# A change to a kernel

A Trainium2 kernel in Tile. Each change is traced through the code before it is run; then its result is given, and at the end why.

## The inputs

From the reference program:

~~~python
D_MODEL = 1024
BATCH = 1
SEQ = 512
DEPTH = 1
HEAD_DIM = 64
N_HEADS_A = 8
N_KV_A = 2
GROUP_A = N_HEADS_A // N_KV_A
N_HEADS_B = 8
WINDOW = 128
WIN_BLOCK = 128
T5_BUCKETS = 32
T5_MAX_DIST = 128
GRID_W = 64
NA_ROWS = 8
NA_COLS = 16
PEER_HEADS = 8
PEER_KEYS = 128
N_EXPERTS = PEER_KEYS * PEER_KEYS
PEER_QDIM = 256
PEER_HALF = PEER_QDIM // 2
PEER_TOPK = 16
PEER_CHUNK = 128
EPS = 1e-6
NEG = -1e30
W_QA = N_HEADS_A * HEAD_DIM
W_KVA = N_KV_A * HEAD_DIM
W_B = N_HEADS_B * HEAD_DIM
D_MIX = W_QA + W_B
D_IN = W_QA + 2 * W_KVA + 3 * W_B
IN_SPLITS = [W_QA, W_QA + W_KVA, W_QA + 2 * W_KVA, W_QA + 2 * W_KVA + W_B, W_QA + 2 * W_KVA + 2 * W_B]
A_Q_HEADS = 8
A_KV_HEADS = 2
A_GROUP = A_Q_HEADS // A_KV_HEADS
B_HEADS = 4
B_V_DIM = 2 * HEAD_DIM
A_Q = A_Q_HEADS * HEAD_DIM
A_KV = A_KV_HEADS * HEAD_DIM
B_QK = B_HEADS * 2 * HEAD_DIM
B_V = B_HEADS * B_V_DIM
MIX_WIDTH = A_Q + B_V
IN_WIDTH = A_Q + 2 * A_KV + 2 * B_QK + B_V
D_FF = 4 * D_MODEL
ROPE_THETA = 10000.0
def setup_inputs(seed=0):
    out = dict(first_inputs(seed))
    for name, value in second_inputs(seed + 1).items():
        if name != "x":
            out[name + "_2"] = value
    return out
def setup_inputs(seed=0):
    import zlib
    import numpy as np
    out = dict(_drawn_inputs(seed))
    spreads = {}
    factors = {'norm1_g': 4.501,
     'sink_a': 8.0,
     'out_norm_a': 4.168,
     'out_norm_b': 4.125,
     'a_q_norm_g_2': 8.0,
     'a_k_norm_g_2': 8.0,
     'b_q_norm_g_2': 5.29,
     'b_k_norm_g_2': 7.051,
     'lambda_q1_2': 5.926,
     'lambda_k1_2': 4.593,
     'lambda_q2_2': 4.564,
     'lambda_k2_2': 8.0}
    for name, (base, spread) in spreads.items():
        noise = np.random.default_rng([zlib.crc32(name.encode()), seed]).standard_normal(out[name].shape)
        drawn = base * np.exp(spread * noise) if base else spread * noise
        out[name] = __import__('jax').numpy.asarray(drawn.astype(out[name].dtype))
    for name, factor in factors.items():
        out[name] = (out[name] * factor).astype(out[name].dtype)
    return out
~~~

## The kernel

This version passes the check below. Parts that the changes do not touch are left out, as marked.

~~~python
from contextlib import ExitStack, contextmanager, nullcontext
import numpy as np
import concourse.bass as bass
import concourse.tile as tile
from concourse import mybir
F32 = mybir.dt.float32
F32R = mybir.dt.float32r
F16 = mybir.dt.float16
U32 = mybir.dt.uint32
I32 = mybir.dt.int32
AF = mybir.ActivationFunctionType
ALU = mybir.AluOpType
AX = mybir.AxisListType
PSUM = bass.MemoryType.PSUM
P = 128
T = 512
D = 1024
KD = 8
EPS = 1e-6
NEG = -1e30
ROWS, COLS = 8, 64
NCH = 128
GRP = 8
NPRE = 44
EARLY = 0
AT = 1
def _groups():
    pre, fresh = [list(range(*r, 2)) for r in ((0, NPRE), (NPRE, NCH))]
    ngrp, out = NCH // GRP, []
    for g in range(ngrp):
        n = 1 if g == 0 else (len(pre) + ngrp - g - 1) // (ngrp - g)
        pairs = [pre.pop(0) for _ in range(n)]
        pairs += [fresh.pop(0) for _ in range(GRP // 2 - n)]
        out.append([c + j for c in pairs for j in range(2)])
    assert not pre and not fresh
    return out
GROUPS = _groups()
RSQRT_SEED = float(0x5F3759DF)
BOFF = [0, 2, 5, 8, 10]
GSC = 2.0 ** 15
KORD = (0, 1, 4, 5, 2, 6, 7, 3)
BAND = [(0, 2), (0, 3), (1, 4), (2, 4)]
VEC_COLS = {
# ... lines 44 to 47 left out
NVEC = 105
def build(tc, a, out, stop=None, tap=None):
    nc = tc.nc
    PE, V, S, G = nc.tensor, nc.vector, nc.scalar, nc.gpsimd
# ... lines 52 to 54 left out
    def nm(s):
        cnt[0] += 1
        return f"{s}_{cnt[0]}"
    def taps(name, ap):
        if tap and name in tap:
            st(tap[name], ap)
    def f(ap):
        return ap.bitcast(F32)
    def bc(ap, axis, shape):
        return ap.unsqueeze(axis).broadcast_to(shape)
    with (
        tc.tile_pool(name="const", bufs=1) as cp,
        tc.tile_pool(name="act", bufs=1) as actp,
        tc.tile_pool(name="w", bufs=1) as wp,
        tc.tile_pool(name="ps", bufs=2, space=PSUM) as pp,
        tc.tile_pool(name="dr", bufs=1, space=bass.MemoryType.DRAM) as dp,
    ):
        phase = [None]
        PSB = {"mm": 2, "S": 3, "T": 2, "O": 1}
        def psum(tag="mm"):
            return pp.tile([P, T], F32, name=nm("p" + tag), tag=tag, bufs=PSB[tag])
        TB = {"sq": 3, "nt": 2, "ot": 2, "g": 2, "acc": 2}
        pools = {}
        def scoped(key, **kw):
            es = ExitStack()
            pools[key] = es.enter_context(tc.tile_pool(name=nm(key), **kw))
            return es
        def big(name="g"):
            tag = name if name in TB else "g"
            return pools["tmp"].tile([P, T], F32, name=nm(name), tag=tag, bufs=TB[tag])
        def small(name, n=4):
            return cp.tile([P, n], F32, name=nm(name), tag=f"sm{n}", bufs=4 if n == 16 else 12)
        def tmp(name, shape=(P, T), dt=F32, bufs=2):
            return phase[0].tile(list(shape), dt, name=nm(name), tag=name, bufs=bufs)
        ident = cp.tile([P, P], F32, name="ident")
        ones = cp.tile([P, P], F32, name="ones")
        vec = cp.tile([P, NVEC], F32, name="vec")
        ada = cp.tile([P, 48], F32, name="ada")
        rrs = cp.tile([P, T], F32, name="rrs")
        xt = cp.tile([P, KD, T], F32, name="xt")
        ah = actp.tile([P, KD, T], F32R, name="ah")
        al = actp.tile([P, KD, T], F32R, name="al")
        def vcol(name):
            o, n = VEC_COLS[name]
            return vec[:, o:o + n]
        def rawtile():
            return wp.tile([P, 1024], F32, name=nm("wr"), tag="wr", bufs=3)
        def wtile():
            return wp.tile([P, 1024], F32R, name=nm("w"), tag="w", bufs=6)
        def load_split(src, dst=None):
            raw = rawtile()
            hi, lo = dst or (wtile(), wtile())
            ld(raw, src)
            S.copy(hi, raw)
            G.tensor_tensor(lo, raw, f(hi), op=ALU.subtract)
            return hi, lo
        def mm3(ps, wh, wl, xh, xl, first, last):
            PE.matmul(ps, wh, xh, start=first, stop=False)
            PE.matmul(ps, wh, xl, start=False, stop=False)
            PE.matmul(ps, wl, xh, start=False, stop=last)
        firsts = []
        def start(srcs, ws=None, ks=range(KD)):
            ps, done = [], []
            ws = ws or [load_split(s) for s in srcs]
            def go(order=range(KD), tail=False):
                if not ps:
                    ps.extend(psum(t) for t in ("mm", "mm", "S", "O")[:len(ws)])
                n = len(done)
                last = n + len(order) == KD
                steps = [(k, j) for k in order[:-2 if tail else None] for j in range(len(ws))]
                if tail:
                    steps += [(k, j) for j in range(len(ws)) for k in order[-2:]]
                for k, j in steps:
                    (hi, lo), c = ws[j], slice(k * P, (k + 1) * P)
                    mm3(ps[j], hi[:, c], lo[:, c], ah[:, ks[k]], al[:, ks[k]],
                        not n and k == order[0], last and k == order[-1])
                done.extend(order)
                if len(done) == KD:
                    firsts.extend(ps)
            go.ws, go.ps = ws, ps
            return go
        def linear_t(src, tag="mm", queued=True, ks=range(KD), dst=None):
            if firsts and queued:
                return firsts.pop(0)
            hi, lo = load_split(src, dst)
            ps = psum(tag)
            for k in range(KD):
                c = slice(k * P, (k + 1) * P)
                mm3(ps, hi[:, c], lo[:, c], ah[:, ks[k]], al[:, ks[k]], k == 0, k == KD - 1)
            return ps
        def to_rows(ps, factor=None):
            sb = big("cp")
            if factor is None:
                S.copy(sb, ps)
            else:
                V.tensor_tensor(sb, ps, factor, op=ALU.mult)
            pr = psum("mm")
            for t in range(4):
                PE.transpose(pr[:, t * P:(t + 1) * P], sb[:, t * P:(t + 1) * P], ident)
            return pr
        def rsqrt(y, v, scale, src=None):
            V.tensor_scalar(v, v if src is None else src, scale, EPS, op0=ALU.mult, op1=ALU.add)
            newton(y, v)
        def newton(y, v):
            V.tensor_scalar(y.bitcast(I32), v.bitcast(I32), 1, None, op0=ALU.logical_shift_right)
            V.tensor_scalar(y.bitcast(I32), y.bitcast(I32), -1.0, RSQRT_SEED, op0=ALU.mult, op1=ALU.add)
            t = small("nr", max(8, v.shape[1]))[:, :v.shape[1]]
            for _ in range(3):
                V.scalar_tensor_tensor(t, y, -0.5, y, op0=ALU.mult, op1=ALU.mult)
                V.tensor_tensor(t, t, v, op=ALU.mult)
                V.scalar_tensor_tensor(y, t, 1.5, y, op0=ALU.add, op1=ALU.mult)
        class Sums:
            def __init__(self, n, acc=None, tile=None, scale=None, eng=G, apart=1):
                self.apart, self.last = min(n - 1, apart), []
                self.n, self.i, self.acc = n, 0, acc or (lambda: big("acc"))
                self.tile = tile or (lambda: big("sq"))
                self.scale, self.eng = scale, eng
            def add(self, x):
                kw = {} if self.scale is None else {"scale": self.scale[:, self.i:self.i + 1]}
                if self.i == 0:
                    self.acc = self.acc()
                sq = self.acc if self.i == 0 else self.tile()
                S.activation(sq, x, AF.Square, **kw)
                self.i += 1
                if self.i > self.n - self.apart:
                    self.last.append(sq)
                elif self.i > 1:
                    self.eng.tensor_tensor(self.acc, sq, self.acc, op=ALU.add)
            def columns(self, parts=None):
                parts = parts or [self.acc] + self.last
                ps = psum("T")
                for t in range(4):
                    for j, p in enumerate(parts):
                        PE.matmul(ps[:, t * P:(t + 1) * P], p[:, t * P:(t + 1) * P], ones,
                                  start=j == 0, stop=j == len(parts) - 1)
                return ps.rearrange("p (t n) -> p t n", t=4)[:, :, 0]
        def spread(y):
            dg = big("dg")
            ps = psum("T")
            for t in range(4):
                c = slice(t * P, (t + 1) * P)
                V.tensor_scalar(dg[:, c], ident, y[:, t:t + 1], None, op0=ALU.mult)
                PE.matmul(ps[:, c], ones, dg[:, c], start=True, stop=True)
            return ps
        def token_rstd(sums, dim):
            v, y = small("v"), small("y")
            rsqrt(y, v, 1.0 / dim, sums.columns())
            return y
        def late_rstd(sums, dim):
            v, y, c = small("v"), small("y"), sums.columns([sums.acc])
            V.tensor_scalar(v, c, 1.0 / dim, EPS, op0=ALU.mult, op1=ALU.add)
            V.scalar_tensor_tensor(v, sums.columns(sums.last), 1.0 / dim, v, op0=ALU.mult, op1=ALU.add)
            newton(y, v)
            return y
        def rstd_of(sums, dim):
            return spread(token_rstd(sums, dim))
        def rstd(tiles, dim):
            sums = Sums(len(tiles))
            for x in tiles:
                sums.add(x)
            return rstd_of(sums, dim)
        def split_to(k, src, bias=None, pool=False):
            if bias is None:
                S.copy(ah[:, k], src)
                (G if pool else V).tensor_tensor(al[:, k], src, f(ah[:, k]), op=ALU.subtract)
            elif pool:
                S.activation(src, src, AF.Identity, bias=bias)
                S.copy(ah[:, k], src)
                G.tensor_tensor(al[:, k], src, f(ah[:, k]), op=ALU.subtract)
            else:
                S.activation(ah[:, k], src, AF.Identity, bias=bias)
                V.scalar_tensor_tensor(al[:, k], src, bias, f(ah[:, k]), op0=ALU.add, op1=ALU.subtract)
        def scaled_to_act(k, gcol, pool=True, j=0):
            if k % 2 and pool:
                t = big("sc")
                S.activation(t, xt[:, k], AF.Copy, scale=gcol[:, k - j:k - j + 1])
                split_to(k, t, None, True)
            else:
                S.activation(ah[:, k], xt[:, k], AF.Copy, scale=gcol[:, k - j:k - j + 1])
                V.scalar_tensor_tensor(al[:, k], xt[:, k], gcol[:, k - j:k - j + 1], f(ah[:, k]),
                                       op0=ALU.mult, op1=ALU.subtract)
        def norm_k(k, gcol, rr, shift=None):
            t = big("nt")
            V.scalar_tensor_tensor(t, xt[:, k], gcol[:, k:k + 1], rr, op0=ALU.mult, op1=ALU.mult)
            split_to(k, t, None if shift is None else shift[:, k:k + 1], k % 2 == 1)
        def norm_to_act(gcol, rr, shift=None):
            for k in range(KD):
                norm_k(k, gcol, rr, shift)
        def unperm(ap):
            return ap.rearrange("p (c r) -> p r c", r=ROWS)
        def plain(ap):
            return ap
        def evac_q(pool, ps_rows, view, scale):
            qs = pool.tile([P, T], F32R, name=nm("qs"), tag="qs", bufs=4)
            src = view(ps_rows)
            o = lambda ap: ap.rearrange("p (r c) -> p r c", r=ROWS) if view is unperm else ap
            S.activation(o(qs[0:64]), src, AF.Copy, scale=scale)
            V.scalar_tensor_tensor(o(qs[64:128]), src, scale, o(f(qs[0:64])), op0=ALU.mult, op1=ALU.subtract)
            return qs
        def evac_k(pool, ps_rows, view, tag="ks", bufs=8):
            k1 = pool.tile([P, T], F32R, name=nm("k1"), tag=tag, bufs=bufs)
            k2 = pool.tile([P, T], F32R, name=nm("k2"), tag=tag, bufs=bufs)
            src = view(ps_rows)
            o = lambda ap: ap.rearrange("p (r c) -> p r c", r=ROWS) if view is unperm else ap
            S.copy(o(k1[0:64]), src)
            V.tensor_tensor(o(k1[64:128]), src, o(f(k1[0:64])), op=ALU.subtract)
            S.copy(k2[64:128], f(k1[0:64]))
            V.tensor_copy(k2[0:64], f(k1[64:128]))
            return k1, k2
        def split_v(vst, ps):
            src = ps.rearrange("p (t h d) -> p t h d", t=4, d=64)
            S.copy(vst[:, :, :, 0], src)
            V.tensor_tensor(vst[:, :, :, 1], src, f(vst[:, :, :, 0]), op=ALU.subtract)
        def diag(col):
            d = phase[0].tile([P, P], F32, name=nm("diag"), tag="diag", bufs=4)
            G.tensor_tensor(d, ident, col.broadcast_to([P, P]), op=ALU.mult)
            return d
        def pv_out(po, dst, perm):
            t = big("ot")[0:64]
            S.copy(t, po[64:128])
            i0, i1 = po[0:64], t
            if perm:
                i0 = i0.rearrange("p (r c) -> p r c", r=ROWS)
                i1 = i1.rearrange("p (r c) -> p r c", r=ROWS)
                dst = unperm(dst)
            V.tensor_tensor(dst, i0, i1, op=ALU.add)
        def load_half(src, hf):
            raw, w = rawtile(), wtile()
            c = slice(T * hf, T * hf + T)
            ld(raw[:, :T], src[:, c])
            S.copy(w[:, :T], raw[:, :T])
            G.tensor_tensor(w[:, T:], raw[:, :T], f(w[:, :T]), op=ALU.subtract)
            return w
        def half_mm(ps, w, ks, i, first=True, last=True):
            c, k = slice(i * P, (i + 1) * P), ks[i]
            mm3(ps, w[:, c], w[:, T:][:, c], ah[:, k], al[:, k], first and i == 0, last and i == 3)
        def park(n, w, ks, xsrc, gate=None, tag="mm"):
            ps = psum(tag)
# ... lines 293 to 295 left out
            ld(x, xsrc[:, n])
            if gate is None:
                S.copy(xt[:, n], ps)
                G.tensor_tensor(x, x, vcol("final_g")[:, n:n + 1].broadcast_to([P, T]), op=ALU.mult)
# ... lines 300 to 302 left out
            G.tensor_tensor(xt[:, n], xt[:, n], x, op=ALU.add)
        def residual(order, src, xsrc, gate=None, acc=None, r=None, each=None, tags={}, parked={}, ks=range(KD)):
            for i, n in enumerate(order):
                if n in parked:
                    x, ps = xt[:, n], parked[n]()
                else:
                    ps = linear_t(src[n], tags.get(n, "mm"), True, ks)
                    x = big("xr")
                    ld(x, xsrc[:, n])
                if gate is None:
                    if n not in parked:
                        V.scalar_tensor_tensor(x, x, vcol("final_g")[:, n:n + 1], r, op0=ALU.mult, op1=ALU.mult)
                    ins = V.tensor_tensor(xt[:, n], ps, x, op=ALU.add)
                else:
                    ins = V.scalar_tensor_tensor(xt[:, n], ps, gate[:, n:n + 1], x, op0=ALU.mult, op1=ALU.add)
                if acc is not None:
                    acc.add(xt[:, n])
                if each is not None:
                    with tc.issue_after(ins.ins):
                        each(i)
        V.memset(ones, 1.0)
# ... lines 324 to 327 left out
        def ada_unit(jt, raw, silu, pool=False):
            ld(raw, a["w_ada"][jt])
            if pool:
                G.tensor_tensor(raw, raw, silu, op=ALU.mult)
                S.activation(raw, raw, AF.Copy, accum_out=ada[:, jt:jt + 1])
            else:
                V.tensor_tensor_reduce(raw, raw, silu, scale=1.0, scalar=0.0, op0=ALU.mult, op1=ALU.add,
                                       accum_out=ada[:, jt:jt + 1])
        def ada_bias(cols):
            V.tensor_tensor(ada[:, cols], ada[:, cols], vcol("b_ada")[:, cols], op=ALU.add)
        tmp_scope = scoped("tmp", bufs=2)
        with tc.tile_pool(name="b1", bufs=1) as bp:
            phase[0] = bp
            ca = bp.tile([P, D], F32, name="ca")
            ld(ca, a["c"])
            S.activation(ca, ca, AF.Silu)
            cd = dp.tile([P, D], F32, name="cd")
            st(cd, ca)
            pt = [[bp.tile([P, 2, 3, 256], F32R, name=f"pt{i}{j}") for j in "hl"] for i in range(2)]
            vsb = bp.tile([P, 4, 8, 2, 64], F32R, name="vsb")
            def spare(n):
                return bp.tile([P, 10 * P], F32, name=nm("ar"), tag=("s", "bb")[n % 2], bufs=2)[:, :D]
# ... lines 350 to 357 left out
            gm = cp.tile([P, 8], F32, name="gm1")
            ws = []
            WHEN = {0: (4,), 1: (5,), 2: (0,), 3: (1,), 4: (14,), 5: (15,)}
            def spare_w(i):
                return [p_.rearrange("p a b q -> p (a b q)")[:, :D] for p_ in pt[i]]
            for k in range(KD):
                for j in range(2):
                    ada_unit(k + 8 * j, spare(j), ca, j == 0 and k % 2 == 1)
                for n in WHEN.get(k, ()):
                    j = len(ws)
                    dst = None if j < 3 else (wv[:, :D], wv[:, D:2 * D]) if j == 3 else spare_w(j - 4)
                    ws.append(load_split(w1[n], dst))
# ... lines 370 to 373 left out
            at = [k for k in range(KD) for _ in WHEN.get(k, ())]
            for ps_tag in ("S", "S", "S", "O", "mm", "mm")[:len(ws)]:
                firsts.append(psum(ps_tag))
            for _, k, j in sorted((max(2 * k, 2 * at[j] + 1), k, j) for k in range(KD) for j in range(len(ws))):
                c = slice(k * P, (k + 1) * P)
                mm3(firsts[j], ws[j][0][:, c], ws[j][1][:, c], ah[:, k], al[:, k], k == 0, k == KD - 1)
# ... lines 380 to 387 left out
            def soft(qs, kk, bias, sink):
                mx, den, rd = small("mx"), small("den"), small("rd")
                pss = [psum("S") for _ in range(3)]
                st_ = bp.tile([P, 10 * P], F32, name=nm("s"), tag="s", bufs=2)
                sl = []
                for qt in range(4):
# ... lines 394 to 402 left out
                    sl.append(s)
                if sink is None:
                    V.tensor_scalar(mx, mx, -1.0, None, op0=ALU.mult)
                else:
                    V.tensor_scalar(mx, mx, sink, -1.0, op0=ALU.max, op1=ALU.mult)
                for qt in range(4):
                    S.activation(sl[qt], sl[qt], AF.Exp, bias=mx[:, qt:qt + 1], accum_out=den[:, qt:qt + 1])
                if sink is not None:
                    es = small("es")
                    S.activation(es, mx, AF.Exp, bias=sink)
# ... lines 413 to 446 left out
            vsa = bp.tile([P, 4, 2, 2, 64], F32R, name="vsa")
            split_v(vsa, vtp)
            def proj_a(i):
                qps = linear_t(w1[i])
                qss = [evac_q(bp, qps[64 * j:64 * j + 64], unperm, 0.125) for j in range(2)]
                return [(0, i, j, qss[j], ks[(2 * i + j) // 4]) for j in range(2)]
            NV = len(ws) - 4
            def values(i):
                split_v(vsb[:, :, 2 * i:2 * i + 2], to_rows(linear_t(w1[14 + i])))
            def proj_b(i):
                if i >= NV:
                    values(i)
                qps = linear_t(w1[6 + i])
                qss = [evac_q(bp, qps[64 * j:64 * j + 64], plain, 0.125) for j in range(2)]
                kps = linear_t(w1[10 + i])
                kss = [evac_k(bp, kps[64 * j:64 * j + 64], plain) for j in range(2)]
                return [(1, i, j, qss[j], kss[j]) for j in range(2)]
            def front(hd):
                kind, i, j, qs, kk = hd
                h = 2 * i + j
                if kind == 0:
                    bt = bp.tile([P, 3 * P], F32, name=nm("ba"), tag="ba", bufs=2)
                    ld(bt, a["bias_a"][h])
                    return soft(qs, kk, lambda qt: bt[:, (BAND[qt][0] - qt + 1) * P:(BAND[qt][1] - qt + 1) * P],
                                vcol("sink_a")[:, h:h + 1])
                bt = bp.tile([P, 10 * P], F32, name=nm("bb"), tag="bb", bufs=2)
                ld(bt, a["bias_b"][h])
                return soft(qs, kk, lambda qt: bt[:, BOFF[qt] * P:BOFF[qt + 1] * P], None)
            def back(hd, sm):
                kind, i, j, _, _ = hd
                h = 2 * i + j
                vst = (lambda kt: vsb[:, kt, h]) if kind else (lambda kt: vsa[:, kt, h // 4])
                mix(sm, vst, pt[h % 2], o[64 * j:64 * j + 64, 4 * kind + i], kind == 0)
                if j == 1:
                    (acc_a, acc_b)[kind].add(o[:, 4 * kind + i])
                ada_unit(16 + i + 4 * kind if j else late.pop(0), rawtile(), ca)
            def out_norm(y, g0, gn):
                rr = spread(y)
                for k in range(4):
                    t = big("nt")
                    V.scalar_tensor_tensor(t, o[:, g0 + k], vcol(gn)[:, k:k + 1], rr, op0=ALU.mult, op1=ALU.mult)
                    split_to(g0 + k, t, None, k % 2 == 1)
            wo = a["w_out"]
            acc_a, acc_b = Sums(4), Sums(4)
            late = list(range(24, 40))
            order = [(proj_a, 0), (proj_a, 1), (proj_b, 0), (proj_a, 2), (proj_b, 1), (proj_a, 3), (proj_b, 2), (proj_b, 3)]
            heads = []
            prev = None
            nxt = order[0][0](order[0][1])
            for pi in range(8):
                cur = nxt
                for j, hd in enumerate(cur):
                    if pi == 7 and j == 0:
                        ada_bias(slice(16, 20))
                        ws = [load_half(wo[n], 0) for n in range(4)]
                        out_norm(ya, 0, "out_norm_a")
                    sm = front(hd)
                    if j == 0 and pi + 1 < 8:
                        nxt = order[pi + 1][0](order[pi + 1][1])
                        for i in range(NV if pi == 0 else 0):
                            values(i)
                    if pi == 6 and j == 1:
                        ya = token_rstd(acc_a, 512)
                    if pi == 7:
                        for n in (2 * j, 2 * j + 1):
                            park(n, ws[n], range(4), a["x"], gate1)
                    if prev is not None:
                        back(*prev)
                    prev = (hd, sm)
            full = {}
            def first_half(n, tag):
                full[n] = ps, w = psum(tag), load_half(wo[n], 0)
                for i in range(4):
                    half_mm(ps, w, range(4), i, True, False)
            def other_half(ps, w, ks, alone):
                for i in range(4):
                    half_mm(ps, w, ks, i, alone)
                return ps
# ... lines 525 to 549 left out
            def raw_half(n):
                u = big("cp")
                V.tensor_tensor(u, parts[n][0], rrs, op=ALU.mult)
                return u
# ... lines 554 to 556 left out
            def ada_pair(n):
                for j in range(2):
                    if late:
                        ada_unit(late.pop(0), spare(j), ca)
# ... lines 561 to 566 left out
        gm = cp.tile([P, 8], F32, name="gm2")
# ... lines 568 to 572 left out
        gd = dp.tile([16, P, NCH * 32], F32, name="gd")
        zd = dp.tile([NPRE, P, T], F32, name="zd")
        z_scope = scoped("z", bufs=1)
        def ztile():
            return pools["z"].tile([P, T], F32, name=nm("z"), tag="z", bufs=3)
        def sumtile():
            return pools["x"].tile([P, T], F32, name=nm("s"), tag="s", bufs=3)
        def xtile():
            return pools["x"].tile([P, 1024], F32R, name=nm("wx"), tag="wx", bufs=5)
        tmats = {}
        def fast_scopes():
            t_scope, x_scope = scoped("t", bufs=1), scoped("x", bufs=1)
            for n in "hl":
                tmats[n] = pools["t"].tile([P, 4, 4, 256], F32R, name=nm("t" + n), tag="t" + n)
            return t_scope, x_scope
        def t_operands(k):
            th, tl = tmats["h"], tmats["l"]
            b1, b2 = sumtile(), sumtile()
            t4 = f(xtile()).rearrange("p (i t) -> p i t", i=4)
            V.tensor_tensor(b1, f(ah[:, k]), f(al[:, k]), op=ALU.add)
            V.tensor_tensor(b2, f(ah[:, k + 4]), f(al[:, k + 4]), op=ALU.add)
            V.tensor_tensor(t4[:, 0], b1[:, 256:], b1[:, :256], op=ALU.subtract)
            V.tensor_tensor(t4[:, 1], b2[:, 256:], t4[:, 0], op=ALU.subtract)
            V.tensor_tensor(t4[:, 2], b2[:, 256:], b1[:, 256:], op=ALU.subtract)
            V.tensor_tensor(t4[:, 3], t4[:, 1], b2[:, :256], op=ALU.subtract)
            S.copy(th[:, k], t4)
            V.tensor_tensor(tl[:, k], t4, f(th[:, k]), op=ALU.subtract)
        def fast_pair(src, c, act, out):
            r0, r1 = rawtile(), f(xtile())
            ld(r0, src[c])
            ld(r1, src[c + 1])
            half = lambda t, i: t[:, 512 * i:512 * i + 512].rearrange("p (a b) -> p a b", a=2)
            a11, a12, a21, a22 = half(r0, 0), half(r0, 1), half(r1, 0), half(r1, 1)
            s1, s2, s4, s3 = [sumtile().rearrange("p (a b) -> p a b", a=2) for _ in range(4)]
            bmat = lambda kh, tj: [(t[:, 4 * kh:4 * kh + 4, 256 * tj:256 * tj + 256]) for t in (ah, al)]
            tmat = lambda i: [t[:, :, i - 1] for t in (tmats["h"], tmats["l"])]
            lft, rgt = slice(0, 256), slice(256, 512)
            def product(a, b, ps, w, eng=G):
                wv = w.rearrange("p (i a b) -> p i a b", i=2, a=2)
                hi, lo = wv[:, 0], wv[:, 1]
                S.copy(hi, a)
                eng.tensor_tensor(lo, a, f(hi), op=ALU.subtract)
                for k in range(4):
                    wh, wl = w[:, k * P:(k + 1) * P], w[:, 512 + k * P:512 + (k + 1) * P]
                    PE.matmul(ps, wh, b[0][:, k], start=k == 0, stop=False)
                    PE.matmul(ps, wh, b[1][:, k], start=False, stop=False)
                    PE.matmul(ps, wl, b[0][:, k], start=False, stop=k == 3)
            V.tensor_tensor(s1, a21, a22, op=ALU.add)
            V.tensor_tensor(s2, s1, a11, op=ALU.subtract)
            p16 = psum("T")
            product(a11, bmat(0, 0), p16[:, lft], wtile())
            V.tensor_tensor(s4, a12, s2, op=ALU.subtract)
            V.tensor_tensor(s3, a11, a21, op=ALU.subtract)
            product(s2, tmat(2), p16[:, rgt], xtile())
            q = pools["z"].tile([P, 3, 256], F32, name=nm("q"), tag="q", bufs=1)
            u2 = pools["z"].tile([P, 256], F32, name=nm("u2"), tag="u2", bufs=1)
            S.copy(q[:, 0], p16[:, lft])
            V.tensor_tensor(u2, q[:, 0], p16[:, rgt], op=ALU.add)
            p57 = psum("S")
            product(s1, tmat(1), p57[:, lft], wtile())
            product(s3, tmat(3), p57[:, rgt], xtile())
            V.tensor_tensor(q[:, 1:3], p57.rearrange("p (i t) -> p i t", i=2), bc(u2, 1, [P, 2, 256]), op=ALU.add)
            z1 = ztile()
            V.tensor_tensor(z1[:, rgt], q[:, 2], p57[:, lft], op=ALU.add)
            p23 = psum("S")
            product(a12, bmat(1, 0), p23[:, lft], wtile(), V)
            product(s4, bmat(1, 1), p23[:, rgt], xtile())
            z0 = q[:, 0:2].rearrange("p i t -> p (i t)")
            V.tensor_tensor(z0, z0, p23, op=ALU.add)
            act(z0)
            out(c, z0)
            p4 = psum("T")
            product(a22, tmat(4), p4[:, lft], wtile())
            V.tensor_tensor(z1[:, lft], q[:, 2], p4[:, lft], op=ALU.subtract)
            act(z1)
            out(c + 1, z1)
        def plain_z(c, tag="mm"):
            z = ztile()
            S.activation(z, linear_t(a["u"][c], tag, False), AF.Gelu_apprx_tanh)
            return z
        def pre():
            for c in range(NPRE):
                st(zd[c], plain_z(c))
                yield
        pre = pre()
        with tc.tile_pool(name="tk", bufs=1) as kp:
            ee = [kp.tile([P, 4, 8, 16], F32, name=f"ee{i}") for i in range(3)]
            iot = kp.tile([P, P, 2], F16, name="iot")
# ... lines 661 to 663 left out
            io16 = kp.tile([P, 8, 2], F16, name="io16")
            V.tensor_copy(io16, iot[:, 0:16, 0].rearrange("p (a j) -> p a j", j=2))
            SH = (P, 2, 4, 16)
            HK = (P, 8, 16)
            def flat(ap):
                return ap.rearrange("p h t k -> p (h t) k")
# ... lines 670 to 731 left out
            with tc.tile_pool(name="qy", bufs=1) as yp:
                phase[0] = yp
                vv = yp.tile([P, 2, 8, 4, 16], F32, name="vv")
                ii = yp.tile([P, 2, 8, 4, 16], U32, name="ii")
                def sub_keys():
                    skh, skl = [], []
                    for g in range(2):
                        raw = rawtile()
                        hi = yp.tile([P, 8, P], F32R, name=f"skh{g}")
                        lo = yp.tile([P, 8, P], F32R, name=f"skl{g}")
# ... lines 742 to 749 left out
                for hh in range(16):
# ... lines 751 to 754 left out
                    ytile = lambda n, shape=(P, T), dt=F32, bufs=2: yp.tile(list(shape), dt, name=nm(n), tag=n, bufs=bufs)
# ... lines 756 to 784 left out
            with tc.tile_pool(name="gg", bufs=2) as gp:
                phase[0] = gp
                silu = gp.tile([P, D], F32, name="silu", bufs=1)
                ld(silu, cd)
                for tt in range(4):
# ... lines 790 to 797 left out
                    for sub in range(4):
                        gev = gp.tile([P, P, 32], F32, name=nm("gev"), tag="gev")
                        for q in range(2):
                            t0 = sub * 32 + q * 16
                            sh = [P, 8, P, 2]
                            lt, rh, rl = (gp.tile(sh, F16, name=nm(n), tag=n) for n in ("lt", "rh", "rl"))
# ... lines 804 to 821 left out
                        if sub % 2:
                            ada_unit(40 + 2 * tt + sub // 2, gp.tile([P, D], F32, name=nm("ar"), tag="ar"), silu)
# ... lines 824 to 827 left out
        if stop == "tk":
            with tc.tile_pool(name="dbg", bufs=2) as bp:
                for b in range(16):
                    g = bp.tile([P, NCH * 32], F32, name=nm("g"), tag="g")
                    ld(g, gd[b])
                    st(tap["gd"][b], g)
            return
        vmats = []
        pin = [None]
        @contextmanager
        def pinned():
            with tc.issue_after(pin[0].ins) if pin[0] is not None else nullcontext():
                yield
        def second_raw():
            return pools["x"].tile([P, 1024], F32, name=nm("xr"), tag="xr", bufs=2)
        def v_operands(m, b11, b21, pinned=pinned):
            th, tl = vmats[m]
            b1, b2 = ztile(), ztile()
            t4 = f(xtile()).rearrange("p (i t) -> p i t", i=4)
            G.tensor_tensor(b1, f(b11[0]), f(b11[1]), op=ALU.add)
            G.tensor_tensor(b2, f(b21[0]), f(b21[1]), op=ALU.add)
            with pinned():
                V.tensor_tensor(t4[:, 0], b1[:, 256:], b1[:, :256], op=ALU.subtract)
                V.tensor_tensor(t4[:, 1], b2[:, 256:], t4[:, 0], op=ALU.subtract)
                V.tensor_tensor(t4[:, 2], b2[:, 256:], b1[:, 256:], op=ALU.subtract)
                V.tensor_tensor(t4[:, 3], b2[:, :256], t4[:, 1], op=ALU.subtract)
                S.copy(th, t4)
                ins = V.tensor_tensor(tl, t4, f(th), op=ALU.subtract)
            if pinned is not nullcontext:
                pin[0] = ins
        def fast_prep(n, na, src):
            nf = len(vmats)
            r0, r1 = rawtile(), second_raw()
            ld(r0, src[n])
            ld(r1, src[n + 1])
            part = lambda t, s_: t.rearrange("p (m s d) -> p m s d", s=2, d=P)[:, :nf, s_]
            a11, a12, a21, a22 = part(r0, 0), part(r0, 1), part(r1, 0), part(r1, 1)
            sums = []
            for _ in range(2):
                sm_, w = sumtile(), xtile()
                sums.append((sm_.rearrange("p (i m d) -> p i m d", i=2, d=P), sm_, w))
            (s12, _, _), (s34, _, _) = sums
            s1, s2, s3, s4 = s12[:, 0], s12[:, 1], s34[:, 0], s34[:, 1]
            with pinned():
                V.tensor_tensor(s1, a21, a22, op=ALU.add)
                V.tensor_tensor(s2, s1, a11, op=ALU.subtract)
                V.tensor_tensor(s3, a11, a21, op=ALU.subtract)
                pin[0] = V.tensor_tensor(s4, a12, s2, op=ALU.subtract)
            def parted(src, w):
                n = src.shape[1]
                S.copy(w[:, :n], src)
                G.tensor_tensor(w[:, n:2 * n], src, f(w[:, :n]), op=ALU.subtract)
                return w, n
            ff = 2 * nf * P
            w0 = parted(r0[:, :ff], wtile())
            for _, sm_, w in sums:
                parted(sm_, w)
            w0 = w0, parted(r0[:, ff:], wtile())
            w1 = parted(r1[:, :ff], wtile()), parted(r1[:, ff:], wtile())
            return w0, w1, [w for _, _, w in sums]
        def fast_down(n, ats, gate, w0, w1, sums):
            nf, na = len(vmats), len(ats)
            def raw(ws, i):
                w, n = ws[i >= 2 * nf]
                return [w[:, j * n + (i % (2 * nf)) * P:][:, :P] for j in range(2)]
            swt = lambda w, i, m: [w[:, T * j + (i * nf + m) * P:][:, :P] for j in range(2)]
            lft, rgt = slice(0, 256), slice(256, 512)
            act = lambda i, c: [t[:, c] for t in ats[i]]
            tmat = lambda i, m: [t[:, i - 1] for t in vmats[m]]
            def product(ps, w, x, plain=None, half=None):
                rest = range(2 * nf, na) if plain else ()
                for i in rest:
                    mm3(ps, *raw(plain, i), *act(i, half), i == 2 * nf, w is None and i == na - 1)
                for m in range(nf if w else 0):
                    mm3(ps, *w(m), *x(m), not rest and m == 0, m == nf - 1)
            p16 = psum("T")
            product(p16[:, lft], lambda m: raw(w0, 2 * m), lambda m: act(2 * m, lft))
# ... lines 905 to 908 left out
            q = pools["z"].tile([P, 3, 256], F32, name=nm("q"), tag="q", bufs=1)
            u2 = pools["z"].tile([P, 256], F32, name=nm("u2"), tag="u2", bufs=1)
# ... lines 911 to 914 left out
            product(p57[:, rgt], lambda m: swt(sums[1], 0, m), lambda m: tmat(3, m))
            pin[0] = V.tensor_tensor(q[:, 1:3], p57.rearrange("p (i t) -> p i t", i=2), bc(u2, 1, [P, 2, 256]), op=ALU.add)
            z0 = q[:, 0:2].rearrange("p i t -> p (i t)")
            V.tensor_tensor(z0, z0, p23, op=ALU.add)
# ... lines 919 to 927 left out
        def add_out(n, ps, gate):
            if gate is None:
                V.tensor_tensor(xt[:, n], ps, xt[:, n], op=ALU.add)
            else:
                V.scalar_tensor_tensor(xt[:, n], ps, gate[:, n:n + 1], xt[:, n], op0=ALU.mult, op1=ALU.add)
        def down(ats, src, gate, done=None):
            na = len(ats)
            half = 3 * na // 4
            def run(ps, w, cs):
                for c in cs:
                    q = slice(c * P, (c + 1) * P)
                    mm3(ps, w[0][:, q], w[1][:, q], *ats[c], c == 0, c == na - 1)
            for n in range(KD):
                if n == 0:
                    ws = [load_split(src[n]) for n in range(2)]
                    if vmats:
                        prep = fast_prep(2, na, src)
                    for m in range(EARLY, len(vmats)):
                        v_operands(m, ats[2 * m], ats[2 * m + 1])
                    pss = [psum(), psum()]
                    for cs in (range(half), range(half, na)):
                        for ps, w in zip(pss, ws):
                            run(ps, w, cs)
                if 2 <= n < (KD if done is None else KD - 2) and vmats:
                    if n % 2 == 0:
                        fast_down(n, ats, gate, *(prep if n == 2 else fast_prep(n, na, src)))
                else:
                    if n < 2:
                        ps = pss[n]
                    else:
                        w, ps = load_split(src[n]), psum()
                        run(ps, w, range(na))
                    add_out(n, ps, gate)
                if done is not None:
                    done(n)
        xd = dp.tile([P, KD, T], F32, name="xd")
        g12 = cp.tile([P, 8], F32, name="g12")
        V.tensor_tensor(g12, vcol("final_g"), vcol("attn_norm_g_2"), op=ALU.mult)
        def final_sums(n):
            st(xd[:, n], xt[:, n])
            acc1.add(xt[:, n])
            acc2.add(xt[:, n])
            for k in {5: (4, 5, 0, 1, 2, 3), 6: (6,), 7: (7,)}.get(n, ()):
                scaled_to_act(k, g12, False)
        t_scope, x_scope = fast_scopes()
        def acc_tile():
            return f(xtile())[:, :T]
        acc1, acc2 = [Sums(KD, acc_tile, ztile, s, V) for s in (None, vcol("final_g"))]
        with tc.tile_pool(name="pe", bufs=1) as ep:
            phase[0] = ep
            def gate_tile():
                return second_raw().rearrange("p (b j t) -> p b j t", b=16, j=2)
            def gate_pair(c):
                gt = gate_tile()
                ld(gt.rearrange("p b e t -> p b (e t)"), gd[:, :, c * 32:(c + 2) * 32].rearrange("b p w -> p b w"))
                return gt
            def gated(z, gt, j):
                r3 = lambda ap: ap.rearrange("p (b t) -> p b t", t=32)
                V.tensor_tensor(r3(z), r3(z), gt[:, :, j], op=ALU.mult)
                xh, xl = [ep.tile([P, T], F32R, name=nm("a" + s), tag="a" + s, bufs=GRP) for s in "hl"]
                S.copy(xh, z)
                pin[0] = V.tensor_tensor(xl, z, f(xh), op=ALU.subtract)
                return xh, xl
            def early(n):
                if 1 <= n <= 4:
                    t_operands(n - 1)
            tv = ep.tile([P, 2, 4, 256], F32R, name="tv")
            for gi, chunks in enumerate(GROUPS):
                if gi == 1:
                    vmats.extend([(tv[:, 0], tv[:, 1]), (ah[:, 0:4, 256:], al[:, 0:4, 256:])])
                ats = {}
                pairs = chunks[::2]
                order = pairs[:1] + pairs[-2:-1] + pairs[1:-2] + pairs[-1:]
                for c in order:
                    gt = gate_pair(c)
                    def use(cc, z, gt=gt):
                        ats[cc] = gated(z, gt, cc % 2)
                    if c < NPRE:
                        for j in range(2):
                            z = ztile()
                            ld(z, zd[c + j])
                            use(c + j, z)
                    elif gi == 0:
                        for j in range(2):
                            use(c + j, plain_z(c + j, "S"))
                    else:
                        fast_pair(a["u"], c, lambda z: S.activation(z, z, AF.Gelu_apprx_tanh), use)
                    if vmats and EARLY and c == order[AT]:
                        v_operands(0, ats[chunks[0]], ats[chunks[1]], nullcontext)
                after = early if gi == 0 else final_sums if gi == len(GROUPS) - 1 else None
                down([ats[c] for c in chunks], a["v"][gi], gate2, after)
        vmats.clear()
        pin[0] = None
        taps("x1p", xt)
        taps("ada", ada)
        if stop == "peer":
            return
        w2 = a["w_in_2"]
        go = start([w2[4], w2[0], w2[5]])
        go((4, 5))
        c1, c2 = acc1.columns(), acc2.columns()
# ... lines 1029 to 1039 left out
        V.tensor_tensor(v2, c2, y1, op=ALU.mult)
        V.tensor_tensor(v2, v2, y1, op=ALU.mult)
        rsqrt(y2, v2, 1.0 / D)
        r12, q12 = [cp.tile([P, 16], F32, name=n) for n in ("r12", "q12")]
        y12 = small("y")
        V.tensor_tensor(y12, y1, y2, op=ALU.mult)
        each = lambda ap: ap.rearrange("p (a t h) -> p a t h", a=2, t=4)
        V.tensor_copy(each(r12), y12.unsqueeze(1).unsqueeze(3).broadcast_to([P, 2, 4, 2]))
        V.tensor_tensor(q12, r12, r12, op=ALU.mult)
        with tc.tile_pool(name="b2", bufs=1) as bp:
            phase[0] = bp
            o = xt
            rowv = bp.tile([P, 8, 64], F32, name="rowv")
            ld(rowv, a["rowv"])
            lam = small("lam")
            gk = bp.tile([P, 64], F32, name="gk")
            V.tensor_tensor(gk, rowv[:, 2], rowv[:, 3], op=ALU.mult)
            sg = bp.tile([P, 1], F32, name="sg")
            V.tensor_scalar(sg, vcol("b_subln_g_2"), 1.0 - (0.8 - 0.6), None, op0=ALU.mult)
            PTB = 3
            VB0 = 2
            r12s = bp.tile([P, T], F32, name="r12s")
            S.copy(r12s, spread(y12))
            S.copy(rrs, spread(y1))
            def head_rstd(rs, ss):
                n = ss.shape[1]
                V.tensor_tensor(ss, ss, q12[:, :n], op=ALU.mult)
                rsqrt(rs, ss, 1.0 / 64)
                V.tensor_tensor(rs, rs, r12[:, :n], op=ALU.mult)
            def pt_tiles():
                return [bp.tile([P, 4, 256], F32R, name=nm("pt" + s), tag="pt" + s, bufs=PTB) for s in "hl"]
            def stile():
                return bp.tile([P, T], F32, name=nm("s"), tag="s", bufs=6)
            def row_sums(ps, ss):
                row = qp.tile([P, T], F32, name=nm("row"), tag="row", bufs=3)
                S.copy(row, ps)
                sq = big("sq")
                S.activation(sq, ps, AF.Square)
                V.tensor_reduce(ss, sq.rearrange("p (g d) -> p g d", d=64), axis=AX.X, op=ALU.add)
                return row
            def normed(row, rs, tab=None, gmul=None):
                d3 = row.rearrange("p (g d) -> p g d", d=64)
                V.tensor_tensor(d3, d3, bc(rs, 2, [P, 8, 64]), op=ALU.mult)
                r4 = row.rearrange("p (t h d) -> p t h d", t=4, d=64)
                if gmul is not None:
                    V.tensor_tensor(d3, d3, bc(gmul, 1, [P, 8, 64]), op=ALU.mult)
                if tab is not None:
                    gc, gs = tab
                    rot = big("rot")
# ... lines 1089 to 1096 left out
            def to_cols(row):
                pc = psum("T")
                for t in range(4):
                    PE.transpose(pc[:, t * P:(t + 1) * P], row[:, t * P:(t + 1) * P], ident)
                return pc
            def put_t(pst, pts, qt):
                hi = pts[0][:, :, (qt % 2) * P:(qt % 2 + 1) * P]
                lo = pts[1][:, :, (qt % 2) * P:(qt % 2 + 1) * P]
                src = pst.rearrange("p (j q) -> p j q", q=P)
                S.copy(hi, src)
                V.tensor_tensor(lo, src, f(hi), op=ALU.subtract)
            with tc.tile_pool(name="qk2", bufs=1) as qp:
                tabs = []
                for gi in range(2):
                    gc = qp.tile([P, 4, 64], F32, name=f"gc{gi}")
                    gs = qp.tile([P, 4, 2, 2, 16], F32, name=f"gs{gi}")
# ... lines 1113 to 1118 left out
                lj = qp.tile([P, 2, 64], F32, name="lj")
# ... lines 1120 to 1124 left out
                def one_row(src, tab):
                    ss, rs = small("ss", 8), small("rs", 8)
                    row = row_sums(to_rows(linear_t(src)), ss)
                    head_rstd(rs, ss)
                    normed(row, rs, tab)
                    return row
                vsa = qp.tile([P, 4, 2, 2, 64], F32R, name="vsa2")
# ... lines 1132 to 1138 left out
                vbh = qp.tile([P, 4, T], F32R, name="vbh")
                vbl = qp.tile([P, 4, T], F32R, name="vbl")
                ksa = []
                def pa(i):
                    qrow = one_row(w2[i], tabs[0]) if i else qrow0
                    yield
                    if i == 0:
                        kcp = to_cols(krow)
                        ksa.extend(evac_k(qp, kcp[64 * j:64 * j + 64], plain, "ksa", 4) for j in range(2))
                    qcp = to_cols(qrow)
                    yield [(0, 2 * i + j, evac_q(qp, qcp[64 * j:64 * j + 64], plain, 0.125), ksa[i // 2])
                           for j in range(2)]
                def vb(h, ps=None):
                    vp = to_rows(ps or linear_t(w2[14 + h]), r12s).rearrange("p (t d) -> p t d", t=4)
                    c = slice(h * P, (h + 1) * P)
                    S.copy(vbh[:, :, c], vp)
                    V.tensor_tensor(vbl[:, :, c], vp, f(vbh[:, :, c]), op=ALU.subtract)
                def pb(h):
                    ss, rs = small("ss", 16), small("rs", 16)
                    vps = linear_t(w2[14 + h]) if h >= VB0 else None
                    qps = linear_t(w2[6 + h])
                    if vps is not None:
                        vb(h, vps)
                    kps = linear_t(w2[10 + h])
# ... lines 1163 to 1173 left out
                def half_front(hd, hf):
                    kind, h, qs, kk = hd
                    res = []
                    for qt in (2 * hf, 2 * hf + 1):
# ... lines 1178 to 1189 left out
                        else:
                            bt = qp.tile([P, T], F32, name=nm("bd"), tag="bd", bufs=2)
# ... lines 1192 to 1237 left out
                        def scale(y):
                            V.scalar_tensor_tensor(o[:, 4 + h], ov, sg[:, 0:1], spread(y), op0=ALU.mult, op1=ALU.mult)
                        def norm():
                            y = token_rstd(sums, P)
                            pending.append(lambda: scale(y))
                        pending.append(norm)
                wo = a["w_out_2"]
                half1, half2 = KORD[:4], KORD[4:]
                order = [(pa, 0), (pb, 0), (pa, 1), (pb, 1), (pa, 2), (pb, 2), (pb, 3), (pa, 3)]
                gens = [fn(i) for fn, i in order]
                next(gens[0])
                for h, ps in enumerate([linear_t(w2[14 + h]) for h in range(VB0)]):
# ... lines 1250 to 1254 left out
                def do_back(hd, hf, res):
                    if pending:
                        pending.pop(0)()
                    if hf == 0:
                        pos[id(hd)] = psum("O")
                    po = pos[id(hd)]
                    half_back(hd, hf, res, po)
                    if hf == 1:
                        finish(hd, po)
                for pi in range(8):
                    cur = nxt
                    steps = [(hd, hf) for hd in cur for hf in range(2)]
                    for si, (hd, hf) in enumerate(steps):
                        res = half_front(hd, hf)
                        if si == 0 and pi + 1 < 8:
                            next(gens[pi + 1])
                        if pi == 7:
# ... lines 1272 to 1278 left out
                            if si > 1:
                                go(((0, 1, 2, 3), (4, 5))[si - 2])
                        if prev is not None:
                            do_back(*prev)
                        prev = (hd, hf, res)
# ... lines 1284 to 1308 left out
        def relu2(z, src=None):
            V.scalar_tensor_tensor(z, z if src is None else src, 0.0, rrs, op0=ALU.max, op1=ALU.mult)
            S.activation(z, z, AF.Square)
        with tc.tile_pool(name="ml", bufs=1) as ep:
            def hidden(c, z):
                xh, xl = [ep.tile([P, T], F32R, name=nm("u" + s), tag="u" + s, bufs=GRP) for s in "hl"]
                S.copy(xh, z)
                pin[0] = V.tensor_tensor(xl, z, f(xh), op=ALU.subtract)
                ats.append((xh, xl))
            tv = ep.tile([P, 2, 4, 256], F32R, name="tv")
# ... lines 1319 to 1343 left out
    def unit_t(w, ks=slice(None)):
        k, n = w.shape
        return c(w.reshape(k // P, P, n // P, P)[ks].transpose(2, 1, 0, 3).reshape(n // P, P, k))
# ... lines 1347 to 1373 left out
    def bucket(rel):
        n = np.abs(rel)
        large = 8 + sum((n >= th).astype(np.int64) for th in (12, 16, 23, 32, 46, 64, 91))
        return np.where(rel > 0, 16, 0) + np.where(n < 8, n, large)
# ... lines 1378 to 1404 left out
def kernel(**inputs):
# ... lines 1406 to 1409 left out
    aps = {k: nc.dram_tensor(f"in_{k}_dram", v.shape, mybir.dt.from_np(v.dtype), kind="ExternalInput").ap()
           for k, v in arrays.items()}
    out = nc.dram_tensor("out_0_dram", (P, KD, T), F32, kind="ExternalOutput").ap()
# ... lines 1413 to 1421 left out
~~~

## The check

Each version is built for the chip and then run in the instruction-level simulator with its race detector on. The run must end, and the outputs must be finite and agree with the reference within bounds. A version can fail by a data race, a semaphore race, a deadlock, NaN or inf, wrong values, a read of memory that it has not written, or a refusal by the build. The simulator fills memory that was never written with NaN and refuses most reads of bytes that still belong to an earlier tile. Tile gives a tile its slot at its first write; tiles of one tag take their slots in the order in which the code first writes them, while other ready work may be reordered; a deadlock over slots is found when the kernel is built. The race detector takes semaphore waits and drains, with what follows from them, as order. Queue order serves between TensorE's matmuls and transposes, except in the row-tile case below; on another engine it does not order a compute instruction's write after an earlier compute instruction's read, whatever the distance. It also counts as data races, when nothing orders them, two engines on one PSUM bank and 32-partition quadrant, reads included; two matmuls from different row tiles of one tiling mode into one bank and quadrant; and two Pool instructions in which different Q7 cores both read or both write the same 16 partitions, the cores being counted from each operand's start partition. A wait on an engine's compute instruction covers its earlier compute instructions. Most reads of SBUF or PSUM bytes last written under another tensor's name are refused, padding included.

## Change 1, to the kernel above

~~~diff
--- before.py
+++ after.py
@@ -489,7 +489,7 @@
             wo = a["w_out"]
             acc_a, acc_b = Sums(4), Sums(4)
             late = list(range(24, 40))
-            order = [(proj_a, 0), (proj_a, 1), (proj_b, 0), (proj_a, 2), (proj_b, 1), (proj_a, 3), (proj_b, 2), (proj_b, 3)]
+            order = [(proj_a, 0), (proj_a, 1), (proj_b, 0), (proj_b, 1), (proj_a, 2), (proj_b, 2), (proj_a, 3), (proj_b, 3)]
             heads = []
             prev = None
             nxt = order[0][0](order[0][1])
~~~

### Trace

1. The diff has one hunk, the list `order` in the first attention phase. Before it was A0, A1, B0, A2, B1, A3, B2, B3. After it is A0, A1, B0, B1, A2, B2, A3, B3. No shape changes. The hunk moves the first writes of tags `qs` and `ks`, the pops of `firsts` and `late`, the writes of `o`, the calls of `acc_a.add`, and the `ada` column each `back` fills.

2. Does `firsts` still hand out the right product? Its entries follow `WHEN`: units 4, 5, 0, 1, 14, 15. `proj_a(0)` and `proj_a(1)` take units 0 and 1. With `NV = len(ws) - 4 = 2`, the two `values(i)` calls at `pi == 0` take 14 and 15. All of this is before the first changed entry, and `if i >= NV: values(i)` handles B2 and B3 itself. No product is swapped.

3. Can `ks` (8 slots) deadlock? Assume the A keys hold four of this tag; their creation is not printed. B0 takes four. B1 is now projected at `pi == 2, j == 0`, after `front(B0,0)`. `ks[(2 * i + j) // 4]` gives A0 and A1 the first key pair, whose last reader is the front of A1 j=1 at `pi == 1`. That frees two slots, and `front(B0,0)` frees two more, so B1's four have room.
   A strict rotation would instead want the second A pair. The old order's B1 at `pi == 3` would then also have waited for A3, and that version passes, so slots come from the free ones. B2 is projected at `pi == 4` and B3 at `pi == 6`; each time the earlier B head pair is finished and only two A slots are held. `qs` has four slots for two pairs in turn. No slot cycle shows.

4. When is each A3 result finished? `back(*prev)` lags one head. A3 was entry 5: its j=0 back ran at `pi=5, j=1`, its j=1 back at `pi=6, j=0`. A3 is now entry 6: its j=0 back runs at the end of `pi=6, j=1`, and its j=1 back at the end of `pi=7, j=0`.

5. Is `acc_a` complete at `ya = token_rstd(acc_a, 512)`? This line runs at `pi == 6 and j == 1`, before that trip's `back`. A0, A1 and A2 have been added. `Sums(4)` has `apart = 1`, so only the fourth add enters `last`. `columns` then takes `[self.acc] + []`: three of four squares, still divided by 512. The list is read when the code is built, so no scheduling adds the fourth. Group A's scale is too large, finite but wrong.

6. What does `out_norm(ya, 0, "out_norm_a")` read at `pi == 7, j == 0`? It reads all 128 partitions of `o[:, 3]`. Partitions 64 to 127 are written by A3 j=1's `back` later in the same trip. The definition of `o` is left out. `park` overwriting `xt[:, 0..3]` after reloading x suggests `o` may share `xt`, in which case the stale bytes are finite x data. This place is surely wrong but does not by itself prove an unwritten read.

7. Which `ada` columns are ready at `ada_bias(slice(16, 20))`, the first statement of `pi == 7, j == 0`? `ada_unit(16 + i + 4 * kind if j else late.pop(0), rawtile(), ca)` fills column 19 only for kind 0, i=3, j=1. Other writers: the early loop fills `k + 8 * j`, columns 0 to 15. `late` starts at 24, and seven j=0 backs have popped 24 to 30. B backs with j=1 fill 20 to 22 by then. None is 19.

8. The read is `V.tensor_tensor(ada[:, cols], ada[:, cols], vcol("b_ada")[:, cols], op=ALU.add)`. `ada` is a fresh constant tile of 48 columns, and its column 19 has no printed writer before this point. In the old order the A3 j=1 back at `pi=6, j=0` wrote it. Now the write comes after in program order, so the derived dependency holds the later `ada_unit(19)` behind this add. The add reads never-written bytes on every schedule. Afterwards `accum_out` replaces column 19, dropping its bias. Lines 324 to 327 are left out and could clear `ada`, but every column is produced by an overwriting `accum_out`, so nothing printed needs such a clear.

9. Remaining places: `pt[h % 2]` is chosen by j in either order; the body of `mix` is left out. `park` at `pi == 7, j == 1` writes `xt[:, 3]` after the late back, in tracked order.

10. Ranking: the bias add on column 19 reads unwritten memory when it executes. The incomplete `ya` and the early `out_norm` are certain wrong values, seen only when outputs are compared. The forecast is a refused read of unwritten memory, with wrong values as the fallback if an unseen line clears `ada`.

Verdict before the run: it reads memory that it has not written, or goes out of bounds (chance of passing: 2 in 100).

### Result

The version read memory that it had not written, or went out of bounds.

~~~text
RuntimeError: Attempt to read data for sbuf tensor ada_72 (id: 9) accessed memory that's partially uninitialized
~~~

## Trying a fix

Steps 7 and 8 found it: `ada_72` is the tile `ada`, its partially uninitialized part column 19 in `ada_bias(slice(16, 20))`. Steps 5 and 6 name the same slip in `ya` and `out_norm`. A3's last `back` must precede all three; the changed `order` can stay.

~~~diff
--- before.py
+++ after.py
@@ -498,4 +498,7 @@
                 for j, hd in enumerate(cur):
                     if pi == 7 and j == 0:
+                        back(*prev)
+                        prev = None
+                        ya = token_rstd(acc_a, 512)
                         ada_bias(slice(16, 20))
                         ws = [load_half(wo[n], 0) for n in range(4)]
@@ -506,6 +509,4 @@
                         for i in range(NV if pi == 0 else 0):
                             values(i)
-                    if pi == 6 and j == 1:
-                        ya = token_rstd(acc_a, 512)
                     if pi == 7:
                         for n in (2 * j, 2 * j + 1):
~~~

A3's last `back` now fills column 19, the upper half of `o[:, 3]` and the fourth square before their readers. `prev = None` keeps it from running twice. The softmax tiles of A3 are released before B3's first front, and `ya` is held for less code, so no slot demand grows. The risk left is a slot or aliasing rule in unprinted lines, or different rounding; both look small. Chance of passing: 88 in 100.

The patched version passed the check.

The run confirms the build, values and race check of the moved `back`; it was not run on a chip. Both hunks were tested together. The patch cures the fault: the producer now precedes its readers, and the new `order` is kept. It gives up the overlap lag at one point, since `front(hd)` for B3's first head is now written after A3's last `back`. The forecast's release of A3's softmax tiles is likely only, as `mix` is left out.

## Why change 1 failed

The deciding rule is the check's: most reads of memory that was never written are refused, and so is this `V.tensor_tensor` read of `ada`. The tile dependencies follow program order, so a producer written after its reader is held behind it and cannot supply it.

Before the change, the place of `(proj_a, 3)` in `order` protected these lines: A3 came at `pi == 5`, and its second back ran at `pi == 6, j == 0`, ahead of `ya`, `ada_bias` and `out_norm`.

A chip would be harmed (not run). The later `accum_out` overwrites column 19, so its bias is lost. By the code's arithmetic, `token_rstd(acc_a, 512)` also sums three of four tiles.

The trace in hindsight. The forecast was right, and steps 7 and 8 decided it. Step 1 says the hunk moves "the pops of `firsts`". In fact the queued pops of units 0, 1, 14 and 15 all precede the first changed entry, as step 2 itself notes.

The result settles the doubt over left-out lines 324 to 327: nothing had initialised the whole range read. Step 5's second fault, three adds before `ya`, is real in the failing code and absent from the patched version, where the fourth add comes in the moved `back`, directly before `ya`. No run showed it by itself. Step 6's sharing of `o` with `xt` and step 3's count of A key tiles rest on unprinted lines and stay unconfirmed.

To carry over. When a list that drives a software-pipelined loop is reordered, find each consumer pinned to a fixed trip such as `pi == 6` or `pi == 7`. Check that the last producer, with its one-head lag, still comes earlier, side work such as `ada_unit` and `acc_a.add` included.
